# A change to a kernel

A Trainium2 kernel in raw Bass. Each change is traced through the code before it is run; then its result is given, and at the end why.

## The inputs

From the reference program:

~~~python
D_MODEL = 1024
BATCH = 1
SEQ = 256
DEPTH = 2
N_MEM = 256
HEAD_DIM = 64
ROPE_THETA = 500000.0
ROPE_FRACTION = 4
RMS_EPS = 1e-6
NEG_INF = -1e30
TINY = 1e-20
DSA_HEADS = 8
DSA_IDX_HEADS = 8
DSA_IDX_DIM = 32
DSA_TOPK = 256
DSA_QBLOCK = 128
MOBA_HEADS = 8
MOBA_BLOCK = 256
MOBA_TOPK = 3
MOBA_QBLOCK = 32
NSA_HEADS = 16
NSA_GROUPS = 4
NSA_CMP_LEN = 32
NSA_CMP_STRIDE = 16
NSA_SEL_LEN = 64
NSA_SEL_TOPK = 16
NSA_WINDOW = 512
NSA_QBLOCK = 32
NSA_FORCE = 1e4
MEM_HEADS = 4
MEM_HEAD_DIM = 128
D_FF = ((8 * D_MODEL + 3 * 256 - 1) // (3 * 256)) * 256
AB_SIZES = (DSA_HEADS * HEAD_DIM, HEAD_DIM, HEAD_DIM, DSA_IDX_HEADS * DSA_IDX_DIM, DSA_IDX_DIM, DSA_IDX_HEADS, MOBA_HEADS * HEAD_DIM, MOBA_HEADS * HEAD_DIM, MOBA_HEADS * HEAD_DIM)
AB_WIDTH = sum(AB_SIZES)
AB_MIX_WIDTH = (DSA_HEADS + MOBA_HEADS) * HEAD_DIM
C_SIZES = (NSA_HEADS * HEAD_DIM,) + (NSA_GROUPS * HEAD_DIM,) * 6 + (NSA_HEADS * 3,)
C_WIDTH = sum(C_SIZES)
C_MIX_WIDTH = NSA_HEADS * HEAD_DIM
def setup_inputs(seed=0):
    out = dict(first_inputs(seed))
    for name, value in second_inputs(seed + 1).items():
        if name != "x":
            out[name + "_2"] = value
    return out
def setup_inputs(seed=0):
    import zlib
    import numpy as np
    out = dict(_drawn_inputs(seed))
    spreads = {}
    factors = {'norm_mem': 8.0,
     'norm_mem_src': 8.0,
     'dsa_q_norm': 8.0,
     'dsa_k_norm': 8.0,
     'moba_q_norm': 8.0,
     'moba_k_norm': 6.549,
     'nsa_q_norm': 8.0,
     'nsa_kcmp_norm': 8.0,
     'nsa_ksel_norm': 8.0,
     'nsa_kwin_norm': 8.0,
     'nsa_cmp_pos_k': 8.0,
     'mem_q_norm': 8.0,
     'mem_k_norm': 8.0,
     'norm1_g_2': 3.481,
     'pool_scale_2': 8.0,
     'conv_b_2': 14.545,
     'rg_b_r_2': 44.74,
     'rg_b_i_2': 64.0,
     'norm2_g_2': 12.571,
     'router_group_b_2': 28.091,
     'router_expert_b_2': 44.747,
     'norm_f_g_2': 8.164}
    for name, (base, spread) in spreads.items():
        noise = np.random.default_rng([zlib.crc32(name.encode()), seed]).standard_normal(out[name].shape)
        drawn = base * np.exp(spread * noise) if base else spread * noise
        out[name] = jnp.asarray(drawn.astype(out[name].dtype))
    for name, factor in factors.items():
        out[name] = (out[name] * factor).astype(out[name].dtype)
    return out
~~~

## The kernel

This version passes the check below. Parts that the changes do not touch are left out, as marked.

~~~python
from contextlib import ExitStack
import math
import numpy as np
import concourse.bass as bass
from concourse import mybir
F32 = mybir.dt.float32
F32R = mybir.dt.float32r
I32 = mybir.dt.int32
ALU = mybir.AluOpType
ACT = mybir.ActivationFunctionType
AX = mybir.AxisListType.X
P = 128
T = 256
C = T // P
D = 1024
KC = D // P
DH = 64
FF = 2816
# ... lines 19 to 24 stand in the diff
ROPE_THETA = 500000.0
HALF = 8
N_CMP = 15
CMP_LEN, CMP_STRIDE = 32, 16
N_EXP, N_GRP, PER_GRP = 16, 4, 4
# ... lines 30 to 34 left out
AQ, AK, AV, IQ, IK, IW, BQ, BK, BV, AB_W = 0, 512, 576, 640, 896, 928, 936, 1448, 1960, 2472
NQ, KCMP, VCMP, KSEL, VSEL, KWIN, VWIN, GT, C_W = 0, 1024, 1280, 1536, 1792, 2048, 2304, 2560, 2608
# ... lines 37 to 47 left out
class Slab:
    def __init__(self, w, c0, width, k, evac, unit, index, done_act, done_dve):
# ... lines 50 to 52 left out
        self.done_act, self.done_dve = done_act, done_dve
        self.order = range(self.units)
class Plan:
    def __init__(self):
# ... lines 57 to 60 left out
        self.items = self.outs = self.emptied = 0
# ... lines 62 to 87 left out
    def turn(self, n, act, dve):
        base = self.turns
        for _ in range(n):
# ... lines 91 to 94 left out
    def item(self, n):
        self.items += n
        return self.items - n
    def attention(self, n, per, tiles):
        batch = self.turns
        for _ in range(n // 2):
            self.turn(1, 0, 1)
            self.turn(1, 1, 0)
        run = Run(n, per, self.item(n), self.outs, batch, self.emptied, tiles)
        self.outs += n
# ... lines 105 to 117 left out
        self.first, self.last = 2, n - 1
# ... lines 119 to 128 left out
class Run:
    def __init__(self, n, per, first, outs, batch, banks, tiles):
        self.prob, self.masked, self.probt = tiles
        self.n, self.per, self.first, self.outs, self.batch, self.banks = n, per, first, outs, batch, banks
# ... lines 133 to 137 left out
        self.branches, self.scale, self.weight, self.first = branches, scale, weight, first
        self.at = (0, branches[0].nk)
        self.width = branches[0].nk + branches[1].nk
def build(nc, a, out):
    ctx = ExitStack()
    with ctx:
        def sb(name, shape, dt=F32):
            return ctx.enter_context(nc.sbuf_tensor("t_" + name, shape, dt))
# ... lines 146 to 148 left out
        def flag(name):
            if name not in flags:
                flags[name] = sem(name)
            return flags[name]
        raw = [sb(f"raw{i}", [P, UNIT]) for i in range(RING)]
        whi = [sb(f"whi{i}", [P, UNIT], F32R) for i in range(RING)]
        wlo = [sb(f"wlo{i}", [P, UNIT], F32R) for i in range(RING)]
        x = sb("x", [P, C, D])
        ahi, alo = sb("ahi", [P, KC, T], F32R), sb("alo", [P, KC, T], F32R)
        bhi, blo = sb("bhi", [P, KC, T], F32R), sb("blo", [P, KC, T], F32R)
        z = sb("z", [P, 9216])
        feat = sb("feat", [P, 5120])
        memo = sb("memo", [P, 4096])
        rows = feat[0:80, 2560:2816].rearrange("r (a n) -> r a n", a=2)
        final_gain = feat[:, 0:D]
        cols = sb("cols", [P, 2, 80])
        ident = sb("ident", [P, P])
        causal = sb("causal", [P, C, T])
        zero = sb("zero", [P, T])
        cmp_bias, cmp_keep = sb("cmp_bias", [P, C, 32]), sb("cmp_keep", [P, C, 1])
        shared = sb("shared", [P, 2600])
# ... lines 170 to 174 left out
        TILES = (tiles(z, 4944, 4), tiles(z, 6992, 2), tiles(feat, 4096, 2))
        TILES1 = (tiles(feat, 0, 4), tiles(z, 5728, 2), tiles(shared, 512, 2))
        best8 = shared[:, 2336:2344]
        item_min, item_sum, item_inv = (sb(n, [P, 64]) for n in ("item_min", "item_sum", "item_inv"))
# ... lines 179 to 184 stand in the diff
        angle = sb("angle", [P, 5, C, HALF])
        gains = sb("gains", [P, 8, DH])
        mem_q_gain, mem_k_gain = sb("mem_q_gain", [P, 2, P]), sb("mem_k_gain", [P, 2, P])
        silu = shared[:, 0:1024].rearrange("p (c a f) -> p c a f", c=C, a=2)
# ... lines 189 to 191 left out
        rhi, rlo = sb("rhi", [P, KC, 20], F32R), sb("rlo", [P, KC, 20], F32R)
        w2 = shared[0:DH, 2344:2472].rearrange("p (a e) -> p a e", a=2)
        pos_rows = shared[0:CMP_LEN, 2472:2600]
        numbers, sumsq = sb("numbers", [P, 16]), sb("sumsq", [P, 2 * C])
# ... lines 196 to 200 left out
        def zv(off, width):
            return z[:, off:off + C * width].rearrange("p (c n) -> p c n", c=C)
        def heads(view, first, n, d):
            return view[:, :, first:first + n * d].rearrange("p c (h d) -> p c h d", d=d)
        raw_loaded = [sem(f"raw_loaded{i}") for i in range(RING_E)]
        hi_done, lo_done, unit_used = (sem(n) for n in ("hi_done", "lo_done", "unit_used"))
        slab_act, slab_dve = sem("slab_emptied_act"), sem("slab_emptied_dve")
        turned, turn_act, turn_dve = sem("turned"), sem("turn_emptied_act"), sem("turn_emptied_dve")
        scored, item_masked, exped = sem("scored"), sem("item_masked"), sem("exped")
        item_weighed, prob_scaled, pved = sem("item_weighed"), sem("prob_scaled"), sem("pved")
        heads_hi, heads_lo = sem("heads_hi"), sem("heads_lo")
        dve_step, act_step, pool_step = sem("dve_step"), sem("act_step"), sem("pool_step")
# ... lines 213 to 219 left out
        L = [{}, {}]
        M = [{}, {}]
        for l in range(2):
            s = L[l]
# ... lines 224 to 232 left out
            if l == 0:
# ... lines 234 to 238 left out
                s["heads"] = plan.attention(16, 4, TILES)
            else:
# ... lines 241 to 250 left out
                s["heads"] = plan.attention(32, 8, TILES1)
            s["out"] = plan.product(a["ab_w_out" if l == 0 else "nsa_w_out"][0], D, evac="dve")
# ... lines 253 to 256 left out
            s["mq"] = plan.product(a["mem_w_q"][l], 256) + plan.product(a["mem_w_q"][l], 256, first=256)
            M[l]["kturn"] = plan.turn(2, 1, 0)
            s["mqturn"] = plan.turn(2, 0, 1)
            s["mheads"] = plan.attention(4, 2, TILES)
            s["mo"] = plan.product(a["mem_w_o"][l], D, k=4, evac="dve")
# ... lines 262 to 264 left out
            s["ff"].start = sum(b["ff"].n for b in L[:l])
# ... lines 266 to 273 left out
        N["pa"] = plan.product(a["proj_a_2"][0], D, k=4, evac="dve")
        N["pb"] = plan.product(a["proj_b_2"][0], D, evac="dve")
        N["oturn"] = plan.turn(4, 1, 1)
        N["out"] = plan.product(a["w_out_2"][0], D, evac="dve")
        N["h2turn"] = plan.turn(4, 1, 1)
        E = plan.experts()
        XN = zv(0, D)
# ... lines 281 to 284 left out
        MEMIN = feat[:, 0:2 * D].rearrange("p (c n) -> p c n", c=C)
        Z0, Z1, ZM = zv(0, AB_W), zv(0, C_W), zv(0, 512)
# ... lines 287 to 345 left out
        over_experts = s_bits[:, 57:60]
# ... lines 347 to 356 left out
        def cmp_bank(c, half_):
            return (SCB if c == 0 else G[2 * ((L[1]["vg"][0].index + 1) % 2):])[half_]
# ... lines 359 to 385 left out
        JOBSM = [pair(ZM, P * i) for i in range(4)]
        def up_bank(b, j, c):
            return G[2 * (L[b.l]["mo"][0].index % 2) + c] if isinstance(j, int) and j == 0 else TB[c]
# ... lines 389 to 422 left out
        def items_mem(l):
            return [Item([Branch(feat[:, T * h + P * c:T * h + P * (c + 1)], memk[l][:, h, :], T, zero[:, :],
                                 [memv[l][:, b, P * h:P * h + P] for b in range(C)],
                                 G[h // 2][:, T * (h % 2) + P * c:T * (h % 2) + P * c + P]) for c in range(C)], P ** -0.5)
                    for h in range(4)]
        mem_q_scale = s_t[:, 48:56].rearrange("p (c h) -> p c h", c=C)
# ... lines 429 to 439 left out
        def _(sp):
# ... lines 441 to 510 left out
            for n, s in enumerate(plan.loads):
                if n == 2:
                    for n_, name in enumerate(("dsa_q_norm", "dsa_k_norm", "moba_q_norm", "moba_k_norm", "nsa_q_norm",
                                               "nsa_kcmp_norm", "nsa_ksel_norm", "nsa_kwin_norm")):
                        load(gains[:, n_, :], a[name].broadcast_to([P, DH]), "gains_in")
                if n == 3:
                    for l in range(2):
                        load(mem_q_gain[:, l, :], a["mem_q_norm"][l:l + 1, :].broadcast_to([P, P]), "more_gains_in")
                        load(mem_k_gain[:, l, :], a["mem_k_norm"][l:l + 1, :].broadcast_to([P, P]), "more_gains_in")
# ... lines 520 to 529 left out
                if s is L[1]["keys"][0]:
                    sp.wait_ge(pved, L[0]["mheads"].outs + 4)
# ... lines 532 to 534 left out
                if s is N["in"][0]:
                    sp.wait_ge(pved, L[1]["mheads"].outs + 4)
# ... lines 537 to 543 left out
                if s is N["pb"][-1]:
                    sp.wait_ge(flag("lru_lo"), 2)
                    sp.dma_start(gain_wide, a["norm2_g_2"].broadcast_to([P, D])).then_inc(flag("moe_gain_in"), 16)
# ... lines 547 to 549 left out
                    sp.dma_start(route_b[:, 0:N_GRP], a["router_group_b_2"].broadcast_to([P, N_GRP])).then_inc(flag("router_in"), 16)
                    sp.dma_start(route_b[:, N_GRP:20], a["router_expert_b_2"].broadcast_to([P, N_EXP])).then_inc(flag("router_in"), 16)
                    sp.dma_start(final_gain, a["norm_f_g_2"].rearrange("(a n) -> a n", a=1).broadcast_to([P, D])).then_inc(flag("final_gain_in"), 16)
# ... lines 553 to 557 left out
        def _(pool):
# ... lines 559 to 568 left out
                                        base=P * c - (CMP_LEN - 1), pattern=[[-CMP_STRIDE, 32]], channel_multiplier=1))
            step(pool.memset(cmp_keep[:, :, :], 1.0))
            for c in range(C):
                step(pool.affine_select(out=cmp_keep[:, c, :], in_=cmp_keep[:, c, :], compare_op=ALU.is_ge, fill=0.0,
                                        base=P * c - (CMP_LEN - 1), pattern=[[-CMP_STRIDE, 1]], channel_multiplier=1))
# ... lines 574 to 581 stand in the diff
                        nk = it.branches[n].nk
                        pn = p_[:, it.at[n]:it.at[n] + nk]
                        ins = pool.tensor_tensor(pn, pn, item_inv[:, 2 * t + n:2 * t + n + 1].broadcast_to([P, nk]), ALU.mult)
                    ins.then_inc(prob_scaled, 1)
            def rope(v, scratch, hf=HALF):
# ... lines 587 to 589 left out
                co, si = (t_[:, :, 0:HALF:HALF // hf].unsqueeze(2).broadcast_to([P, C, n, hf]) for t_ in (cosine, sine))
# ... lines 591 to 597 left out
            def norm_heads(v, first, gs):
                n = v.shape[2]
                r = s_y[:, first:first + C * n].rearrange("p (c h) -> p c h", c=C).unsqueeze(3).broadcast_to([P, C, n, DH])
                step(pool.tensor_tensor(v, v, r, ALU.mult))
                for u_, g in gs:
                    m = u_.shape[2]
                    ins = pool.tensor_tensor(u_, u_, gains[:, g, :].unsqueeze(1).unsqueeze(1).broadcast_to([P, C, m, DH]), ALU.mult)
                step(ins)
                return rope(v, ROPET)
            va, vq, vk = heads(Z0, AQ, 9, DH), heads(Z0, BQ, 8, DH), heads(Z0, BK, 8, DH)
            pool.wait_ge(flag("gains_in"), 16 * 8)
            pool.wait_ge(flag("rotation"), 1)
            pool.wait_ge(slab_act, L[0]["in"][1].done_act)
            pool.wait_ge(slab_dve, L[0]["in"][1].done_dve)
            step(rope(heads(Z0, IQ, 9, 32), ROPET, 4))
# ... lines 613 to 617 left out
                ins = pool.tensor_copy(COPIES[:, :, P + DH * n:P + DH * n + DH], Z0[:, :, AK:AV])
            ins.then_inc(flag("qk_ready0"), 1)
            for n, v, first, g in ((1, vq, 20, N_BQ), (2, vk, 36, N_BK)):
                pool.wait_ge(flag("head_scales"), n + 1)
# ... lines 622 to 628 stand in the diff
            pool.memset(POST_GROUP, 0.0).then_inc(flag("cmp_cleared"), 1)
            pool.wait_ge(flag("keys_normed"), 1)
            keys_ = ((heads(Z1, KSEL, 4, DH), N_KS), (heads(Z1, KWIN, 4, DH), N_KW))
            for v, g in keys_:
                ins = pool.tensor_tensor(v, v, gains[:, g, :].unsqueeze(1).unsqueeze(1).broadcast_to([P, C, 4, DH]), ALU.mult)
# ... lines 634 to 636 left out
            pool.wait_ge(flag("keys_roped"), 1)
            for n, last in ((0, L[1]["q0turn"] + 2), (1, L[1]["q1turn2"] + 1)):
                pool.wait_ge(flag("q_plain1"), n + 1)
                pool.wait_ge(turned, last)
# ... lines 641 to 647 stand in the diff
            pool.wait_ge(turn_act, plan.turn_act[N["uturn"] + 6])
            for g, w in enumerate(POOL_WINDOWS):
                p_, src, span = POOLT[:, g, :], UPT[:, g, :], 1
                cur = src
# ... lines 652 to 657 left out
                step(pool.tensor_tensor(p_[:, w - 1:T], cur[:, w - 1:T], numbers[:, w - 1:w].broadcast_to([P, T - w + 1]), ALU.mult))
# ... lines 659 to 665 left out
            for n in range(2):
                pool.wait_ge(slab_dve, N["out"][n].done_dve)
# ... lines 668 to 678 left out
        def _(act):
# ... lines 680 to 686 left out
            def split_to(end):
                while at[0] < min(end, E.base):
                    u = at[0]
                    hi(u, u % RING, plan.width[u], plan.landed(u))
                    at[0] += 1
# ... lines 692 to 696 left out
            def product(slabs, dst, src=bank_of, scale=True, ahead=2):
                for s in slabs:
                    split_to(s.end + ahead)
                    if s.evac == "both":
                        act.wait_ge(unit_used, s.end)
                        act.activation(dst(s, 0), src(s, 0), ACT.Copy, scale=row_scale[:, 0:1] if scale is True else scale
                                       ).then_inc(slab_act, 1)
# ... lines 704 to 712 left out
            def squares(src, tag, scratch=2048, first=0):
                for c in range(C):
                    ins = act.activation(z[:, scratch + D * c:scratch + D * c + D], src[:, c, :], ACT.Square,
                                         accum_out=sumsq[:, first + c:first + c + 1])
                ins.then_inc(flag("squared_" + tag), 1)
            def head_squares(parts, slabs, tag):
                act.wait_ge(slab_act, slabs[-1].done_act)
                act.wait_ge(slab_dve, slabs[-1].done_dve)
                for src, dst in parts:
                    ins = act.activation(dst, src, ACT.Square)
                ins.then_inc(flag("head_squares_" + tag), 1)
# ... lines 724 to 726 left out
            def attention(items, run, banks, apart=False, between=None):
                n, per = run.n, run.per
                for t in range(0, n + 6, 2):
                    if t < n:
                        for i in (t, t + 1):
                            it, g = items[i], run.first + i
# ... lines 733 to 735 left out
                            for m in range(2):
                                a_, b_ = it.at[m], it.at[m] + it.branches[m].nk
                                ins = act.activation(run.prob[g % 4][:, a_:b_], run.masked[g % 2][:, a_:b_], ACT.Exp, scale=-1.0,
                                                     bias=item_min[:, 2 * i + m:2 * i + m + 1],
                                                     accum_out=item_sum[:, 2 * i + m:2 * i + m + 1])
                            ins.then_inc(exped, 1)
                    if 0 <= t - 4 < n:
                        i = t - 3
                        act.wait_ge(turned, run.batch + i + 1)
                        if i >= 2:
                            act.wait_ge(pved, run.outs + i - 1)
                        w = items[i].width
# ... lines 748 to 750 left out
                    if t >= 6 and (t - 4) % per == 0:
                        k = banks[(t - 4) // per - 1]
                        act.wait_ge(pved, run.outs + t - 4)
                        act.activation(ahi[:, bank_chunks(k, apart), :], G[k][:, :].rearrange("p (k t) -> p k t", k=2),
                                       ACT.Copy).then_inc(heads_hi, 1)
            def mem_attention(run, banks):
                for t in range(8):
                    if t < 4:
                        g = run.first + t
                        act.wait_ge(item_masked, g + 1)
                        for m in range(2):
                            ins = act.activation(run.prob[t][:, T * m:T * m + T], SCB[g % 2][:, T * m:T * m + T], ACT.Exp,
                                                 scale=mem_q_scale[:, m, t:t + 1], bias=mem_bias[:, t, m:m + 1],
                                                 accum_out=item_sum[:, 2 * t + m:2 * t + m + 1])
                        ins.then_inc(exped, 1)
                    i = t - 3
                    if 0 <= i < 4 and i % 2:
                        act.wait_ge(turned, run.batch + i + 1)
                        if i >= 2:
                            act.wait_ge(pved, run.outs + i - 1)
                        act.activation(run.probt[1], TB[(run.batch + i) % 2][:, :], ACT.Copy).then_inc(turn_act, 1)
                    if t >= 5 and t % 2:
                        k = banks[(t - 5) // 2]
                        act.wait_ge(pved, run.outs + t - 3)
                        act.activation(ahi[:, 2 * k:2 * k + 2, :], G[k][:, :].rearrange("p (k t) -> p k t", k=2),
                                       ACT.Copy).then_inc(heads_hi, 1)
            def ff_up_out(b, j, static=True):
                for c in range(C):
# ... lines 779 to 782 left out
                    act.activation(silu[:, c, 0, :], up_bank(b, j, c)[:, 0:FB], ACT.Tanh, scale=half_scale[:, c:c + 1]).then_inc(ff_tanh, 1)
# ... lines 784 to 874 left out
            for part in range(2):
                to_t(L[0]["hturn"], range(2 * part, 2 * part + 2), gain_of(G_MIX[0]), ahi)
# ... lines 877 to 880 left out
            for l in range(2):
                s = L[l]
# ... lines 883 to 888 left out
                if l == 0:
# ... lines 890 to 899 left out
                    head_squares([(heads(Z0, AQ, 9, DH), SQA)], s["in"][0:2], "a")
                    product(s["in"][2:3], z0)
                    split_to(s["in"][2].end + RING)
                    head_squares([(heads(Z0, BQ, 8, DH), SQQ)], s["in"][0:3], "bq")
# ... lines 904 to 906 left out
                    head_squares([(heads(Z0, BK, 8, DH), SQK)], s["in"][0:4], "bk")
# ... lines 908 to 918 left out
                    for n in (1, 2):
                        for v in range(2):
                            split_to(kv[n].unit + v + RING)
                            for i in range(8 * n - 8 + 4 * v, 8 * n - 4 + 4 * v):
# ... lines 923 to 926 left out
                                act.activation(relu_out[g % 3][:, 0:nk], SCB[g % 2][:, 0:nk], ACT.Relu).then_inc(exped, 1)
# ... lines 928 to 932 left out
                    def first_out(t):
                        if t == 18:
                            split_to(kv[3].end + 1)
                    attention(items0(), s["heads"], (2, 3, 0, 1), between=first_out)
                else:
# ... lines 938 to 943 left out
                    head_squares([(heads(Z1, KSEL, 4, DH), SQ1["sel"]), (heads(Z1, KWIN, 4, DH), SQ1["win"])], s["keys"], "keys")
# ... lines 945 to 948 left out
                    head_squares([(heads(Z1, NQ, 8, DH), SQ1["q0"])], s["q0"], "q0")
# ... lines 950 to 958 left out
                    head_squares([(heads(Z1, NQ + 512, 8, DH), SQ1["q1"])], s["q1"], "q1")
# ... lines 960 to 963 left out
                    act.wait_ge(slab_act, s["vg"][-1].done_act)
                    act.wait_ge(slab_dve, s["vg"][-1].done_dve)
# ... lines 966 to 980 left out
                    attention(items1(), s["heads"], (2, 3, 0, 1), True, between=compressed)
                act.wait_ge(slab_dve, M[l]["kv"][-1].done_dve)
                act.activation(zv(4944, 512), memk_rows[l], ACT.Square).then_inc(flag(f"head_squares_mk{l}"), 1)
                product(s["out"][0:1], None)
                to_t(s["mturn"], range(2), gain_of(G_MEM[l]), bhi)
                product(s["out"][1:2], None)
                to_t(s["mturn"], range(2, 4), gain_of(G_MEM[l]), bhi)
                act.wait_ge(slab_dve, s["out"][-1].done_dve)
                squares(x, f"memq{l}")
# ... lines 990 to 996 stand in the diff
                            act.activation(memo[:, 2048 * l + 512 * b:2048 * l + 512 * b + 512],
                                           TB[(M[l]["kturn"] + b) % 2][:, :], ACT.Copy).then_inc(turn_act, 1)
                mem_attention(s["mheads"], (0, 1))
                split_to(s["mo"][-1].end)
# ... lines 1001 to 1004 left out
                act.wait_ge(slab_dve, s["mo"][-1].done_dve)
# ... lines 1006 to 1040 left out
            act.activation(DECAY2, ULT, ACT.Square)
            act.activation(RG, RG, ACT.Tanh).then_inc(flag("decay_tanh"), 1)
            act.wait_ge(slab_act, N["gates"][1].done_act)
            act.wait_ge(slab_dve, N["gates"][1].done_dve)
            act.activation(ZG[:, :, 0:D], ZG[:, :, 0:D], ACT.Tanh, scale=0.5).then_inc(flag("mix_gates"), 1)
# ... lines 1046 to 1056 left out
            act.wait_ge(slab_act, N["gates"][3].done_act)
            act.wait_ge(slab_dve, N["gates"][3].done_dve)
            act.activation(ZG[:, :, D:2 * D], ZG[:, :, D:2 * D], ACT.Tanh, scale=0.5).then_inc(flag("mix_gates"), 1)
# ... lines 1060 to 1072 left out
            act.wait_ge(slab_dve, N["out"][-1].done_dve)
# ... lines 1074 to 1087 left out
        def _(dve):
# ... lines 1089 to 1094 left out
            def split_to(end):
                while at[0] < min(end, E.base):
                    lo(at[0], at[0] % RING, plan.width[at[0]])
                    at[0] += 1
# ... lines 1099 to 1102 left out
            def product(slabs, dst, src=bank_of, scale=True, ahead=2):
                for s in slabs:
                    split_to(s.end + ahead)
                    dve.wait_ge(unit_used, s.end)
                    if s.evac == "both":
                        if scale is None:
                            dve.tensor_copy(dst(s, 1), src(s, 1)).then_inc(slab_dve, 1)
                        else:
                            dve.tensor_scalar(dst(s, 1), src(s, 1), (row_scale if scale is True else scale)[:, 1:2], None,
                                              ALU.mult).then_inc(slab_dve, 1)
                    else:
                        for c in range(C):
                            if dst is None:
                                xs = x[:, c, s.c0:s.c0 + s.width]
                                dve.tensor_tensor(xs, xs, bank_of(s, c), ALU.add).then_inc(slab_dve, 1)
                            else:
                                dst(s, c)
                if slabs[-1].evac == "dve":
# ... lines 1121 to 1140 stand in the diff
                                                       in1=y[:, i:i + 1], op0=ALU.mult, op1=ALU.mult)
                    step(ins)
                    if turn_ < 2:
                        ins = dve.scalar_tensor_tensor(out=y, in0=u, scalar=1.5, in1=y, op0=ALU.add, op1=ALU.mult)
                    else:
                        for i, dst in enumerate(outs):
# ... lines 1147 to 1149 left out
            def row_scales(tag):
                dve.wait_ge(flag("squared_" + tag), 1)
                column_rsqrt(C, (row_scale,))
                if tag[0:3] == "ffn" or tag == "moe":
                    dve.tensor_scalar(half_scale[:, :], row_scale[:, :], 0.5, None, ALU.mult)
                    step(dve.scalar_tensor_tensor(out=half_scale2[:, :], in0=row_scale[:, :], scalar=0.5, in1=row_scale[:, :],
                                                  op0=ALU.mult, op1=ALU.mult))
                if tag[0:4] == "memq":
                    dve.tensor_scalar(half_scale[:, :], row_scale[:, :], P ** -0.5, None, ALU.mult)
                    step(dve.tensor_tensor(half_scale2[:, :], row_scale[:, :], row_scale[:, :], ALU.mult))
# ... lines 1160 to 1178 left out
            def head_norm(parts, d, tag, more=0):
                dve.wait_ge(flag("head_squares_" + tag), 1)
                at_ = 0
                for sq, v, _ in parts:
# ... lines 1183 to 1187 left out
                for _, v, _ in parts:
                    n = v.shape[2]
                    r = s_y[:, at_:at_ + C * n].rearrange("p (c h) -> p c h", c=C).unsqueeze(3).broadcast_to([P, C, n, d])
# ... lines 1191 to 1195 left out
                for _, _, gs in parts:
                    for v, g in gs:
                        n = v.shape[2]
                        ins = dve.tensor_tensor(v, v, g.unsqueeze(1).unsqueeze(1).broadcast_to([P, C, n, d]), ALU.mult)
# ... lines 1200 to 1205 left out
            def attention(items, run, banks, apart=False, between=None, ahead=None):
                n, per = run.n, run.per
                for t in range(0, n + 6, 2):
                    for i in (t, t + 1):
                        if 2 <= i < n + 2:
                            inv = item_inv[:, 2 * i - 4:2 * i - 2]
                            dve.wait_ge(exped, run.first + i - 1)
                            ins = dve.reciprocal(inv, item_sum[:, 2 * i - 4:2 * i - 2])
                            if items[i - 2].weight is not None:
                                step(ins)
                                ins = dve.tensor_tensor(inv, inv, items[i - 2].weight, ALU.mult)
                            ins.then_inc(item_weighed, 1)
                        if i < n:
                            it, g = items[i], run.first + i
# ... lines 1220 to 1227 left out
                    if 0 <= t - 4 < n:
                        i = t - 4
                        dve.wait_ge(turned, run.batch + i + 1)
                        if i >= 2:
                            dve.wait_ge(pved, run.outs + i - 1)
                        w = items[i].width
# ... lines 1234 to 1243 left out
            def mem_q_norm(l, n):
                dve.wait_ge(flag(f"head_squares_memq{l}"), n + 1)
                ss = s_mean[:, 0:2 * C].rearrange("p (c h) -> p c h", c=C)
                step(dve.tensor_reduce(ss, heads(zv(2048, 512), 256 * n, 2, P), AX, ALU.add))
                step(dve.tensor_tensor(ss, ss, half_scale2[:, :].unsqueeze(2).broadcast_to([P, C, 2]), ALU.mult))
                rsqrt(2 * C, P)
# ... lines 1250 to 1279 stand in the diff
                        dve.tensor_tensor(alo[:, 2 * k:2 * k + 2, :], G[k][:, :].rearrange("p (k t) -> p k t", k=2),
                                          ahi[:, 2 * k:2 * k + 2, :].bitcast(F32), ALU.subtract).then_inc(heads_lo, 1)
            def ff_silu_(b, j, static=True):
                n = b.start + j
                for c in range(C):
# ... lines 1285 to 1291 left out
                    ins = dve.scalar_tensor_tensor(out=t1, in0=t1, scalar=half_scale2[:, c:c + 1], in1=up, op0=ALU.mult, op1=ALU.mult)
# ... lines 1293 to 1366 left out
            def choose_over():
# ... lines 1368 to 1371 left out
                step(dve.tensor_tensor(least_big, least.rearrange("p (g i) -> p g i", g=N_GRP),
                                       is_big.unsqueeze(2).broadcast_to([P, N_GRP, PER_GRP]), ALU.mult))
                step(dve.tensor_reduce(least_i, least_big.rearrange("p g i -> p i g"), AX, ALU.add))
                step(dve.tensor_tensor(turned_to, turn_to, least_i.unsqueeze(1).broadcast_to([P, N_OVER, PER_GRP]), ALU.mult))
# ... lines 1376 to 1441 left out
            def angles():
# ... lines 1443 to 1452 left out
                both = raw_angle.unsqueeze(1).broadcast_to([P, 2, C, HALF])
# ... lines 1454 to 1463 left out
            for l in range(2):
                s = L[l]
# ... lines 1466 to 1472 left out
                if l == 0:
# ... lines 1474 to 1479 left out
                    dve.tensor_scalar(s_mean[:, 18:20], sumsq[:, C:2 * C], DH / D, None, ALU.mult)
# ... lines 1481 to 1499 left out
                    def best_keys(t):
# ... lines 1501 to 1505 left out
                        for _ in range(TOPK // 32):
# ... lines 1507 to 1511 left out
                    for n in (1, 2):
                        for v in range(2):
                            split_to(kv[n].unit + v + RING)
                            for i in range(8 * n - 8 + 4 * v, 8 * n - 4 + 4 * v):
                                c, h, g = i // 8, i % 8, s["index"] + i
                                nk = P * (c + 1)
                                dve.wait_ge(exped, g + 1)
# ... lines 1519 to 1536 left out
                    attention(items0(), s["heads"], (2, 3, 0, 1), between=last_keys)
                else:
                    product(s["cmp"] + s["keys"], z1_dst, z1_src)
                    vq = [heads(Z1, NQ, 8, DH), heads(Z1, NQ + 512, 8, DH)]
                    head_norm([(SQ1["sel"], heads(Z1, KSEL, 4, DH), []), (SQ1["win"], heads(Z1, KWIN, 4, DH), [])], DH, "keys")
# ... lines 1542 to 1578 left out
                    def compressed_max(c):
                        dve.wait_ge(flag("cmp_scored"), c + 1)
                        bias = cmp_bias[:, c, :].unsqueeze(1).broadcast_to([P, 4, 32])
# ... lines 1582 to 1590 left out
                        dve.tensor_tensor(by_head(CS[c]), by_head(CS[c]),
                                          s_t[:, 16 * c:16 * c + 16].unsqueeze(2).broadcast_to([P, 16, 32]), ALU.subtract
                                          ).then_inc(flag("cmp_shifted"), 1)
                    def compressed_prob(c):
# ... lines 1595 to 1597 left out
                        step(dve.reciprocal(s_u[:, 0:16], s_t[:, 0:16]))
# ... lines 1599 to 1601 left out
                        dve.tensor_tensor(cp4, cp4, s_u[:, 0:16].unsqueeze(2).broadcast_to([P, 16, 32]), ALU.mult
# ... lines 1603 to 1734 left out
            def mix_a(s_, c):
                g_ = ZG[:, c, s_.c0:s_.c0 + 512]
                dve.scalar_tensor_tensor(out=g_, in0=g_, scalar=1.0, in1=bank_of(s_, c), op0=ALU.add, op1=ALU.mult
                                         ).then_inc(slab_dve, 1)
            def mix_b(s_, c):
                g_, y_ = ZG[:, c, D + s_.c0:D + s_.c0 + 512], ZG[:, c, s_.c0:s_.c0 + 512]
                step(dve.scalar_tensor_tensor(out=g_, in0=g_, scalar=1.0, in1=bank_of(s_, c), op0=ALU.add, op1=ALU.mult))
                dve.tensor_tensor(y_, y_, g_, ALU.add).then_inc(slab_dve, 1)
# ... lines 1743 to 1794 left out
            dve.tensor_tensor(gl, gl, gbest.broadcast_to([P, C, N_GRP]), ALU.subtract).then_inc(flag("route_shifted"), 1)
# ... lines 1796 to 1849 left out
        def _(pe):
# ... lines 1851 to 1856 left out
            def product(slabs, lhi, llo, between=None, left=None, ready=None):
                group = 0
                for s in slabs:
                    if s.index >= 2:
                        before = plan.slabs[s.index - 2]
                        pe.wait_ge(slab_act, before.done_act)
                        pe.wait_ge(slab_dve, before.done_dve)
# ... lines 1864 to 1915 left out
            def attention(items, run, between=None):
                n = run.n
                for t in range(0, n + 6, 2):
# ... lines 1919 to 1931 left out
                    if 0 <= t - 4 < n:
                        for i in (t - 4, t - 3):
                            pe.wait_ge(prob_scaled, run.outs + i + 1)
# ... lines 1935 to 1955 left out
            def mem_attention(items, run, s_):
                for t in range(8):
                    if t < 4:
# ... lines 1959 to 1961 left out
                        pe.wait_ge(exped, g - 1)
# ... lines 1963 to 1965 left out
                    if t == 1:
                        pe.wait_ge(slab_act, s_["mq"][1].done_act)
                        pe.wait_ge(slab_dve, s_["mq"][1].done_dve)
                        turns(s_["mqturn"] + 1, JOBSM[2:4], drain=False)
                    if 0 <= t - 3 < 4:
                        i = t - 3
                        pe.wait_ge(prob_scaled, run.outs + i + 1)
# ... lines 1973 to 2057 left out
            for l in range(2):
                s = L[l]
                if l == 0:
# ... lines 2061 to 2076 left out
                    def two_logits(group):
                        for i in range(index_item[0], index_item[0] + 2):
                            c, h, g = i // 8, i % 8, s["index"] + i
                            r = slice(32 * (h % 4), 32 * (h % 4) + 32)
                            if i >= 2:
                                pe.wait_ge(exped, g - 1)
# ... lines 2083 to 2092 left out
                    def banks_free(t):
                        if t == 6:
                            pe.wait_ge(slab_act, M[1]["kv"][-1].done_act)
                            pe.wait_ge(slab_dve, M[1]["kv"][-1].done_dve)
# ... lines 2097 to 2165 left out
                product(s["out"], ahi, alo, ready=lambda i: pe.wait_ge(heads_lo, s["heads"].banks + 2 * i + 2),
                        between=lambda group:
                        half_t(s["mturn"], 0, xsrc, slab_dve, s["out"][0].done_dve) if group == 6 else None)
                def mq_between(group):
# ... lines 2170 to 2174 left out
                    if group == 6:
                        pe.wait_ge(slab_act, s["mq"][0].done_act)
                        pe.wait_ge(slab_dve, s["mq"][0].done_dve)
# ... lines 2178 to 2181 left out
                pe.wait_ge(heads_lo, s["mheads"].banks + 2)
# ... lines 2183 to 2188 left out
            def slab_turns(n):
                s_ = N["in"][n]
                pe.wait_ge(slab_act, s_.done_act)
                pe.wait_ge(slab_dve, s_.done_dve)
# ... lines 2193 to 2380 left out
~~~

## The check

Each version is built for the chip and then run in the instruction-level simulator with its race detector on. The run must end, and the outputs must be finite and agree with the reference within bounds. A version can fail by a data race, a semaphore race, a deadlock, NaN or inf, wrong values, a read of memory that it has not written, or a refusal by the build. The simulator fills memory that was never written with NaN and refuses most reads of bytes that still belong to an earlier tile.

## Change 1, to the kernel above

~~~diff
--- before.py
+++ after.py
@@ -19,6 +19,7 @@
 FB = 256
 RING = 3
 UNIT = 2048
+SEED = 1597463007.0 - 2.0 ** 30 - 2.0 ** 22
 EPS = 1e-6
 NEG = -1e30
 TAKEN = -3e38
@@ -179,6 +180,7 @@
         s_mean, s_y, s_t, s_u = (sb(n, [P, 64]) for n in ("s_mean", "s_y", "s_t", "s_u"))
         row_scale, half_scale, half_scale2 = (sb(n, [P, C]) for n in ("row_scale", "half_scale", "half_scale2"))
         mem_scale = sb("mem_scale", [P, C])
+        q_sum, q_y, q_t, q_u = (sb(n, [P, 2 * C])[:, :] for n in ("q_sum", "q_y", "q_t", "q_u"))
         s_bits = sb("s_bits", [P, 64], I32)
         cosine, sine = sb("cosine", [P, C, HALF]), sb("sine", [P, C, HALF])
         pos_i, pos_r, pos_f = sb("pos_i", [C, P], I32), sb("pos_r", [C, P]), sb("pos_f", [P, C])
@@ -574,8 +576,23 @@
             for t in range(16):
                 ins = pool.memset(numbers[:, t:t + 1], 1.0 / (t + 1))
             ins.then_inc(flag("masks_ready"), 1)
-            def scale_probs(items, run):
+            def mem_q_scales(l):
+                by_token = lambda v: v.rearrange("p (c h) -> p c h", c=C)
+                pool.wait_ge(flag(f"head_squares_memq{l}"), 2)
+                step(pool.tensor_tensor(by_token(q_sum), by_token(q_sum), half_scale2[:, :].unsqueeze(2).broadcast_to([P, C, 2]), ALU.mult))
+                step(pool.tensor_scalar(q_sum, q_sum, -0.5 / P, -0.5 * EPS, ALU.mult, ALU.add))
+                step(pool.tensor_scalar(q_y.bitcast(I32), q_sum.bitcast(I32), -0.5, SEED, ALU.mult, ALU.add))
+                for _ in range(3):
+                    step(pool.tensor_tensor(q_t, q_y, q_y, ALU.mult))
+                    step(pool.tensor_tensor(q_u, q_t, q_sum, ALU.mult))
+                    step(pool.tensor_scalar(q_u, q_u, 1.5, None, ALU.add))
+                    step(pool.tensor_tensor(q_y, q_y, q_u, ALU.mult))
+                pool.tensor_tensor(mem_q_scale[:, :, 2:4], by_token(q_y), half_scale[:, :].unsqueeze(2).broadcast_to([P, C, 2]),
+                                   ALU.mult).then_inc(flag("mem_q_scaled"), 1)
+            def scale_probs(items, run, first=0):
                 for t, it in enumerate(items):
+                    if t < first:
+                        continue
                     p_ = run.prob[(run.first + t) % 4]
                     pool.wait_ge(item_weighed, run.outs + t + 1)
                     for n in range(2):
@@ -622,7 +639,8 @@
                 norm_heads(v, first, [(v, g)]).then_inc(flag("qk_ready0"), 1)
                 pool.wait_ge(flag("qk_ready0"), n + 1)
             scale_probs(items0(), L[0]["heads"])
-            scale_probs(items_mem(0), L[0]["mheads"])
+            mem_q_scales(0)
+            scale_probs(items_mem(0), L[0]["mheads"], 1)
             pool.wait_ge(flag("row_scale_mix1"), 1)
             pool.memset(VBLK, 0.0)
             pool.memset(HID, 0.0)
@@ -641,7 +659,8 @@
                 rope(heads(Z1, NQ + 512 * n, 8, DH), ROPET1).then_inc(flag("q_roped1"), 1)
                 pool.wait_ge(flag("q_roped1"), n + 1)
             scale_probs(items1(), L[1]["heads"])
-            scale_probs(items_mem(1), L[1]["mheads"])
+            mem_q_scales(1)
+            scale_probs(items_mem(1), L[1]["mheads"], 1)
             pool.wait_ge(pved, L[1]["mheads"].outs + 4)
             pool.memset(GATEW, 0.0).then_inc(flag("gate_weights_zeroed"), 1)
             pool.wait_ge(turned, N["uturn"] + 10)
@@ -990,7 +1009,16 @@
                 split_to(at[0] + 1)
                 for n in range(2):
                     product(s["mq"][n:n + 1], lambda s_, c: ZM[:, c, s_.c0:s_.c0 + 256], scale=1.0)
-                    head_squares([(heads(ZM, 256 * n, 2, P), heads(zv(2048, 512), 256 * n, 2, P))], s["mq"][n:n + 1], f"memq{l}")
+                    if n:
+                        act.wait_ge(slab_act, s["mq"][1].done_act)
+                        act.wait_ge(slab_dve, s["mq"][1].done_dve)
+                        for c in range(C):
+                            for h in range(2):
+                                ins = act.activation(zv(2048, 512)[:, c, 256 + P * h:256 + P * h + P], ZM[:, c, 256 + P * h:256 + P * h + P],
+                                                     ACT.Square, accum_out=q_sum[:, 2 * c + h:2 * c + h + 1])
+                        ins.then_inc(flag(f"head_squares_memq{l}"), 1)
+                    else:
+                        head_squares([(heads(ZM, 0, 2, P), heads(zv(2048, 512), 0, 2, P))], s["mq"][0:1], f"memq{l}")
                     if n == 0:
                         for b in range(2):
                             act.wait_ge(turned, M[l]["kturn"] + 2)
@@ -1121,20 +1149,16 @@
                     dve.wait_ge(slab_dve, slabs[-1].done_dve)
             def rsqrt(n, d, first=0):
                 m, y, t, u = (s_[:, first:first + n] for s_ in (s_mean, s_y, s_t, s_u))
-                step(dve.tensor_scalar(m, m, 1.0 / d, EPS, ALU.mult, ALU.add))
-                step(dve.tensor_scalar(s_bits[:, first:first + n], m.bitcast(I32), 1, None, ALU.logical_shift_right))
-                step(dve.tensor_scalar(y.bitcast(I32), s_bits[:, first:first + n], -1.0, 1597463007.0, ALU.mult, ALU.add))
-                dve.tensor_scalar(m, m, -0.5, None, ALU.mult)
+                step(dve.tensor_scalar(m, m, -0.5 / d, -0.5 * EPS, ALU.mult, ALU.add))
+                step(dve.tensor_scalar(y.bitcast(I32), m.bitcast(I32), -0.5, SEED, ALU.mult, ALU.add))
                 for _ in range(3):
                     step(dve.tensor_tensor(t, y, y, ALU.mult))
                     step(dve.tensor_tensor(u, t, m, ALU.mult))
                     step(dve.scalar_tensor_tensor(out=y, in0=u, scalar=1.5, in1=y, op0=ALU.add, op1=ALU.mult))
             def column_rsqrt(n, outs):
                 m, y, u = (s_[:, 0:n] for s_ in (s_mean, s_y, s_u))
-                step(dve.tensor_scalar(m, sumsq[:, 0:n], 1.0 / D, EPS, ALU.mult, ALU.add))
-                step(dve.tensor_scalar(s_bits[:, 0:n], m.bitcast(I32), 1, None, ALU.logical_shift_right))
-                dve.tensor_scalar(m, m, -0.5, None, ALU.mult)
-                step(dve.tensor_scalar(y.bitcast(I32), s_bits[:, 0:n], -1.0, 1597463007.0, ALU.mult, ALU.add))
+                step(dve.tensor_scalar(m, sumsq[:, 0:n], -0.5 / D, -0.5 * EPS, ALU.mult, ALU.add))
+                step(dve.tensor_scalar(y.bitcast(I32), m.bitcast(I32), -0.5, SEED, ALU.mult, ALU.add))
                 for turn_ in range(3):
                     for i in range(n):
                         ins = dve.scalar_tensor_tensor(out=u[:, i:i + 1], in0=y[:, i:i + 1], scalar=m[:, i:i + 1],
@@ -1250,30 +1274,40 @@
                 step(dve.tensor_tensor(mem_q_scale[:, :, 2 * n:2 * n + 2], s_y[:, 0:2 * C].rearrange("p (c h) -> p c h", c=C),
                                        half_scale[:, :].unsqueeze(2).broadcast_to([P, C, 2]), ALU.mult))
             def mem_attention(l, run, second_turn, banks, first_out):
+                def weigh(i):
+                    dve.wait_ge(exped, run.first + i + 1)
+                    dve.reciprocal(item_inv[:, 2 * i:2 * i + 2], item_sum[:, 2 * i:2 * i + 2]).then_inc(item_weighed, 1)
+                    if i == 0:
+                        dve.wait_ge(item_weighed, run.outs + 1)
                 for t in range(8):
                     if t < 4:
                         g = run.first + t
                         dve.wait_ge(scored, g + 1)
                         step(dve.tensor_reduce(mem_max[:, t, :], SCB[g % 2][:, :].rearrange("p (c n) -> p c n", c=C), AX, ALU.max))
+                        if t == 2:
+                            weigh(1)
+                            dve.wait_ge(flag("mem_q_scaled"), l + 1)
                         dve.scalar_tensor_tensor(out=mem_bias[:, t, :], in0=mem_max[:, t, :], scalar=-1.0, in1=mem_q_scale[:, :, t],
                                                  op0=ALU.mult, op1=ALU.mult).then_inc(item_masked, 1)
                     if t == 0:
                         dve.wait_ge(turned, second_turn + 1)
                         dve.tensor_copy(feat[:, 512:1024], turn_bank(second_turn)[:, :]).then_inc(turn_dve, 1)
-                    if 0 <= t - 1 < 4:
-                        i = t - 1
-                        dve.wait_ge(exped, run.first + i + 1)
-                        dve.reciprocal(item_inv[:, 2 * i:2 * i + 2], item_sum[:, 2 * i:2 * i + 2]).then_inc(item_weighed, 1)
                     if t == 1:
-                        mem_q_norm(l, 1)
-                    if t == 4:
-                        split_to(first_out)
+                        weigh(0)
+                        for m in range(2):
+                            pm = run.prob[0][:, T * m:T * m + T]
+                            ins = dve.tensor_tensor(pm, pm, item_inv[:, m:m + 1].broadcast_to([P, T]), ALU.mult)
+                        ins.then_inc(prob_scaled, 1)
+                    if 3 <= t < 5:
+                        weigh(t - 1)
                     i = t - 3
                     if 0 <= i < 4 and i % 2 == 0:
                         dve.wait_ge(turned, run.batch + i + 1)
                         if i >= 2:
                             dve.wait_ge(pved, run.outs + i - 1)
                         dve.tensor_copy(run.probt[0], TB[(run.batch + i) % 2][:, :]).then_inc(turn_dve, 1)
+                    if t == 5:
+                        split_to(first_out)
                     if t >= 5 and t % 2:
                         k = banks[(t - 5) // 2]
                         dve.wait_ge(heads_hi, run.banks + (t - 5) // 2 + 1)
~~~

### Trace

1. Hunks in order.
 - `SEED` is a Python constant.
 - `q_sum, q_y, q_t, q_u` are four new [P, 4] fp32 tensors.
 - Pool gains `mem_q_scales(l)`, which increments a new flag `mem_q_scaled`, and `scale_probs` gains `first`.
 - Two Pool call sites call `mem_q_scales(l)`, then skip memory item 0.
 - The scalar engine squares `mq` slab 1 in four pieces with `accum_out` into `q_sum`.
 - `rsqrt` and `column_rsqrt` drop `s_bits` and seed from the negative half-mean.
 - The vector `mem_attention` loses `mem_q_norm(l, 1)`, scales item 0 itself, increments `prob_scaled`, and moves `weigh` and `split_to`.

2. Is the new seed right? Let v = mean + eps, so m = -v/2.
 - The bits of v/2 are bits(v) - 2^23. With the sign bit set, the int32 reading is bits(v) - 2^23 - 2^31.
 - Times -0.5 this is -bits(v)/2 + 2^22 + 2^30. Adding `SEED` gives 1597463007 - bits(v)/2, the old seed.
 - For v = 1, bits are 1065353216 and the seed is 1064786399, positive and within int32.
 - The Vector page says integers are computed in fp32. Inputs near 1.1e9 round by about 64 units, trivial in a mantissa that three Newton steps then refine.
 - The old code also finished with m = -0.5·(mean + eps), so the Newton lines see the same m. EPS keeps v positive.

3. Are the steps in those helpers still ordered? In `column_rsqrt`, the write of m is stepped and so is the write of y. The loop's `scalar=m[:, i:i+1]` is therefore read after both. `rsqrt` has the same shape. The old unstepped m write is gone, and no dependency was left on it.

4. Pool's Newton version: q_t = y², q_u = y²·m, q_u + 1.5, y·q_u, each inside `step`, three times. The last product writes `mem_q_scale[:, :, 2:4]` with y·half_scale, where half_scale carries P^-0.5, matching `mem_q_norm`. All operands are SBUF, so Pool may touch them. The GPSIMD page's exact integer path concerns a tensor-tensor add, and the ordinary path is fp32, so a -0.5 factor on int32 views works like the vector one.

5. Who fills `q_sum`? The scalar engine's four activations for c, h in 0..1 write columns 0, 1, 2, 3 (2c+h). `by_token` reads "(c h)", the same order. The increment rides on the fourth activation, and the scalar queue is strict FIFO. n = 0 increments `head_squares_memq` once through `head_squares`, and n = 1 makes it 2, the value `pool.wait_ge(..., 2)` names. `q_y`, `q_t` and `q_u` are each written before being read. The activations read ZM after waits on `slab_act` and `slab_dve` for `mq[1]`, covering both halves.

6. Reuse at l = 1: the scalar engine rewrites `q_sum`. Pool's layer-0 reads precede `mem_q_scaled`, the vector engine waits for that at t = 2, and its `item_masked` increment is waited for by the scalar engine. Closed by `dve.wait_ge(flag("mem_q_scaled"), l + 1)`, with values 1 and 2.

7. Are `half_scale` and `half_scale2` safe for Pool? `row_scales("memq…")` on the vector engine writes them. Pool's wait reaches the vector engine through the scalar wait on `slab_dve` for `mq[1]`. If `row_scales` precedes the vector evacuation of `mq[1]`, the chain holds, because that queue is FIFO. The calling lines fall in 1603–1734 and are left out, so this order cannot be read. The squares for it are issued by the scalar engine before any `mq` product, which fits an early call. The later overwrite for the feed-forward follows the t = 2 wait.

8. Can Pool's write to `mem_q_scale` meet other accesses to s_t 48:56? Pool writes elements 50, 51, 54, 55. The t = 0, 1 readers use 48, 52 and 49, 53, and `mem_q_norm(l, 0)` writes 48, 49, 52, 53. These are disjoint elements. Readers at t = 2 and 3 come after `mem_q_scaled` on the vector engine, and after `item_masked` on the scalar engine. At l = 1, Pool's write follows layer 0's last scalar read: Pool waited for `item_weighed` of item 3, which followed `exped` of item 3.

9. `prob_scaled` now has two incrementers. Could PE's wait for outs+1 be met by Pool's item 1?
 - Vector order: t = 0 masks item 0. t = 1 masks item 1, runs `weigh(0)`, waits `item_weighed` outs+1, then two multiplies, the last incrementing `prob_scaled` to outs+1.
 - t = 2 runs `weigh(1)`, raising `item_weighed` to outs+2.
 - Pool begins at t = 1 in its list and needs outs+2. That reciprocal sits behind the multiply on a FIFO queue, so the vector increment is always first.
 - Items 2 and 3 are weighed at t = 3 and 4; Pool brings the count to outs+2, +3, +4.

10. Is the vector increment after Pool's last one of the main attention? For 16 items, PE waits outs+16 before its last turns. Those lead to `pved`, then `heads_hi`, which precede the output product and the memory attention. It is ordered. At layer 1 Pool's next increment follows its own.

11. Data of item 0: `run.prob[0]`, columns 0:256 and 256:512, are written by the scalar `Exp` to `run.prob[t]` for t = 0. `weigh(0)` waits for `exped` first+1. The reciprocal is waited for by `item_weighed` before `item_inv[:, 0:1]` and `[:, 1:2]` are read. PE turns the tile only after `prob_scaled`.

12. Deadlock?
 - At t = 2 the vector engine waits for Pool, which waits for the scalar squares, which wait for `mq[1]`'s vector evacuation. The removed `mem_q_norm(l, 1)` waited for the same flag value 2 at t = 1, so that evacuation already lies ahead.
 - `weigh(1)` needs `exped` of item 1, masked at t = 1. Score 2 needs `exped` of item 0, not of item 1.
 - t = 3: `weigh(2)` follows mask 3, and the probt copy for i = 0 waits on a turn needing `prob_scaled` outs+1. t = 4: `weigh(3)`.
 - t = 5: the copy for i = 2 waits `pved` outs+1, then `split_to(first_out)`, then `heads_hi`. The split used to stand before that copy; standing later, it delays no copy. No cycle closes.

13. The removed read of the squares scratch: the squares in `zv(2048, 512)` second half are now written by the scalar engine and read by nobody, and the vector engine's removed wait for them is replaced by its wait for `mem_q_scaled`, which Pool raises after waiting for `head_squares_memq` to reach 2.

14. Space: four [P, 4] tensors add 64 bytes per partition before any padding. Printed allocations are large, about 212,300 bytes before the addition: 73,728 ring, 8,192 x, 32,768 activations, 36,864 z, 20,480 feat, 16,384 memo, and roughly 23,900 small tensors. The limit is about 208 KiB. The padding is not counted here, so the exact total is not formed. A refusal stays possible but is not shown.

15. Weighing: the arithmetic agrees, semaphore counts agree, and no wait forms a cycle. The riskiest new access is Pool's cross-engine read of `half_scale`, ordered through `act.wait_ge(slab_dve, s["mq"][1].done_dve)` provided the unseen vector call comes early. Next is the shared `prob_scaled`, closed by `weigh(1)` standing after the item 0 scaling. The forecast is a pass, with some room for the unseen call order and the tight space.

Verdict before the run: it passes the check (chance of passing: 77 in 100).

### Result

The version passed the check.

## Why change 1 passed

A near version failed with a data race:

~~~text
RaceCondition: Single-core race (core 0)
READ(t_s_mean) without proper synchronization with prior op WRITE(t_s_mean) which is DVE instruction #17, but this READ is only synchronized with DVE instructions through #16.
Prior Instruction I-2868 : DVE TensorScalarPtr wait:S[dve_step]>=3 out=[dt.float32@t_s_mean_set:[[64, 128], [1, 2]]] in=[dt.float32@t_s_mean_set:[[64, 128], [1, 2]], -0.5] op0=AluOpType.mult reverse0=False op1=AluOpType.bypass reverse1=False apply_transpose=False is_tensor_scalar_addr=False is_scalar_tensor_tensor=False is_tensor_tensor_scan=False negate_second_output=False 
[cut]
~~~

From that version to this one (the hunks that bear on the fault; 2 others are left out):

~~~diff
--- before.py
+++ after.py
@@ -20,4 +20,5 @@
 RING = 3
 UNIT = 2048
+SEED = 1597463007.0 - 2.0 ** 30 - 2.0 ** 22
 EPS = 1e-6
 NEG = -1e30
@@ -1159,7 +1158,6 @@
             def column_rsqrt(n, outs):
                 m, y, u = (s_[:, 0:n] for s_ in (s_mean, s_y, s_u))
-                step(dve.tensor_scalar(m, sumsq[:, 0:n], 1.0 / D, EPS, ALU.mult, ALU.add))
-                step(dve.tensor_scalar(y.bitcast(I32), m.bitcast(I32), -0.5, 1597463007.0, ALU.mult, ALU.add))
-                dve.tensor_scalar(m, m, -0.5, None, ALU.mult)
+                step(dve.tensor_scalar(m, sumsq[:, 0:n], -0.5 / D, -0.5 * EPS, ALU.mult, ALU.add))
+                step(dve.tensor_scalar(y.bitcast(I32), m.bitcast(I32), -0.5, SEED, ALU.mult, ALU.add))
                 for turn_ in range(3):
                     for i in range(n):
~~~

The easiest place to break is `column_rsqrt`. Its first loop instruction reads `scalar=m[:, i:i+1]` straight after the setup, so the last write of `m` must already be waited for.

In this version one instruction, `step(dve.tensor_scalar(m, sumsq[:, 0:n], -0.5 / D, -0.5 * EPS, ALU.mult, ALU.add))`, leaves `m` final. The stepped seed write to `y` follows it. `SEED` makes that order possible, because it allows for the sign bit and the halving in the bits of `m`.

The near version stepped `m` and `y`, then issued an unstepped `dve.tensor_scalar(m, m, -0.5, None, ALU.mult)` directly before the loop. I-2868 is that instruction: `t_s_mean`, two columns, -0.5, `wait:S[dve_step]>=3`. It is DVE #17, and the read is synchronized only through #16. The reader is cut from the message; likely it is the first `scalar_tensor_tensor` of the loop.

The passing kernel had the same unstepped write, but the stepped write of `y` came after it and covered it.

The deciding rule is the message's. The Vector page agrees: the DRAIN does not make a same-engine read-after-write safe, and a fresh per-partition scalar was measured stale. The near version on a chip: not run.

The trace in hindsight. The forecast was right. Step 3 decided it: both setup writes are stepped, and "The old unstepped m write is gone". It did not say that the old write was covered by the stepped `y` write after it, and step 15 ranked Pool's `half_scale` read and `prob_scaled` as the riskier places.

Step 7 rested on left-out lines for when `row_scales` is called, and on a guess at where they lie. Step 14 did not form the exact space total. The result settles both for the check: the build found room, and no race on `half_scale` was reported. It settles nothing about the chip.

To carry over. When setup instructions on one engine are reordered or merged, check that the last write of each operand still has a waited step between it and the first read. An earlier order may have been covered only by a later stepped instruction.
